# A change to a kernel

A Trainium2 kernel in raw Bass. Each change is traced through the code before it is run; then its result is given, and at the end why.

## The inputs

From the reference program:

~~~python
D_MODEL = 1024
BATCH = 1
SEQ = 512
DEPTH = 1
CHUNK = 64
Q_BLOCK = 128
FOX_HEADS = 8
FOX_HEAD_DIM = 64
FOX_WIDTH = FOX_HEADS * FOX_HEAD_DIM
DIFF_HEADS = 4
DIFF_HEAD_DIM = 64
DIFF_V_DIM = 2 * DIFF_HEAD_DIM
DIFF_WIDTH = DIFF_HEADS * DIFF_V_DIM
N_BRANCH = 2
IN_COLS = 3 * FOX_WIDTH + FOX_HEADS + 3 * DIFF_WIDTH + N_BRANCH * D_MODEL
N_GROUPS = 4
EXPERTS_PER_GROUP = 8
N_EXPERTS = N_GROUPS * EXPERTS_PER_GROUP
TOP_K_EXPERT = 2
D_EXPERT = D_MODEL // 2
MOE_BLOCK = 128
EPS = 1e-6
MIX_WIDTH = D_MODEL
NSA_WIDTH = MIX_WIDTH // 2
NSA_HEAD_DIM = 64
NSA_HEADS = NSA_WIDTH // NSA_HEAD_DIM
NSA_KV_HEADS = 2
NSA_GROUP = NSA_HEADS // NSA_KV_HEADS
NSA_KV_WIDTH = NSA_KV_HEADS * NSA_HEAD_DIM
CMP_STRIDE = 16
CMP_BLOCK = 2 * CMP_STRIDE
CMP_HIDDEN = 4 * NSA_HEAD_DIM
SEL_BLOCK = 64
N_SELECT = 16
WINDOW = 512
FORCED_SCORE = 1.0e4
MLSTM_WIDTH = MIX_WIDTH - NSA_WIDTH
MLSTM_HEADS = 4
MLSTM_V_DIM = MLSTM_WIDTH // MLSTM_HEADS
MLSTM_QK_DIM = MLSTM_V_DIM // 2
def setup_inputs(seed=0):
    out = dict(first_inputs(seed))
    for name, value in second_inputs(seed + 1).items():
        if name != "x":
            out[name + "_2"] = value
    return out
def setup_inputs(seed=0):
    import zlib
    import numpy as np
    out = dict(_drawn_inputs(seed))
    spreads = {}
    factors = {'lam_q1': 8.0,
     'g_subln': 2.99,
     'b_group': 6.534,
     'b_expert': 4.48,
     'g_final': 3.643,
     'cmp_pos_k_2': 64.0,
     'cmp_pos_v_2': 7.589,
     'conv_b_2': 6.98,
     'mlstm_norm_2': 3.799,
     'mix_norm_post_2': 3.595,
     'xattn_norm_pre_2': 4.37,
     'mem_norm_2': 2.757,
     'xattn_norm_post_2': 16.22,
     'ffn_norm_pre_2': 12.398,
     'ffn_norm_post_2': 24.637}
    for name, (base, spread) in spreads.items():
        noise = np.random.default_rng([zlib.crc32(name.encode()), seed]).standard_normal(out[name].shape)
        drawn = base * np.exp(spread * noise) if base else spread * noise
        out[name] = __import__('jax').numpy.asarray(drawn.astype(out[name].dtype))
    for name, factor in factors.items():
        out[name] = (out[name] * factor).astype(out[name].dtype)
    return out
~~~

## The kernel

This version passes the check below. Parts that the changes do not touch are left out, as marked.

~~~python
from contextlib import ExitStack
from itertools import chain
import numpy as np
import concourse.bass as bass
from concourse import mybir
F32 = mybir.dt.float32
FR = mybir.dt.float32r
U32 = mybir.dt.uint32
ALU = mybir.AluOpType
ACT = mybir.ActivationFunctionType
AX = mybir.AxisListType.X
# ... lines 12 to 18 stand in the diff
KC = 4096
NA = 12352
PCOL = {}
# ... lines 22 to 26 left out
        PCOL[name] = (at, at + n)
        at += n
    return at
NPAR = param_layout()
# ... lines 31 to 43 left out
class Signals:
# ... lines 45 to 50 left out
    def sem(self, name):
        if name not in self.sems:
            self.sems[name] = self.ctx.enter_context(self.nc.semaphore(name.replace(" ", "_")))
        return self.sems[name]
    def of(self, eng):
        def done(name, *events, by=1):
# ... lines 57 to 60 left out
            return self.sem(name), by
# ... lines 62 to 79 left out
    def ends(self, stage):
        return [("end", stage, e) for e in ("pe", "ve", "se", "ge") if ("end", stage, e) in self.table]
def build(nc, io):
    with ExitStack() as ctx:
        S = Signals(nc, ctx)
        def sb(name, cols, parts=128, dt=F32):
            return ctx.enter_context(nc.sbuf_tensor(name, [parts, cols], dt))
# ... lines 87 to 91 left out
        ring0 = sb("ring0", 2 * KC)
        arena, arena_r = both("arena", KC + NA)
        Sf, Sr = both("split", 8192)
        Hf, Hr = both("h", 8192)
        OT, OTr = both("ot", 4096)
        junk = sb("junk", 2048)
        con = sb("con", NCON)
        par = sb("par", NPAR)
# ... lines 100 to 102 left out
        idx = sb("idx", 64, dt=U32)
        eidu = sb("eidu", NEX + 1, dt=U32)
        idxx = sb("idxx", 2 * NEX, dt=U32)
        PS = [ctx.enter_context(nc.psum_tensor(f"ps{i}", [128, 512], F32)) for i in range(8)]
        smat = [0]
        def small(n):
# ... lines 109 to 118 left out
        def carve(at, n):
            assert at + n <= NA, (at, n)
            return arena[:, KC + at:KC + at + n]
# ... lines 122 to 124 left out
        def thirds(ap, k):
            return ap.rearrange("p (k n) -> p k n", k=k)
        ident, ones = C("ident"), C("ones")
# ... lines 128 to 131 left out
        sw_hi, sw_lo = OTr[:, 3072:3360], OTr[:, 3360:3648]
        halves = [junk[:, 0:1024], junk[:, 1024:2048]]
# ... lines 134 to 144 stand in the diff
        def dense(job, name, c0, n, kc=8, k0=0, mode="F", group=None):
            e = len(entries)
# ... lines 147 to 155 left out
            src = io[name][k0 * 128:(k0 + kc) * 128, c0:c0 + n].rearrange("(k p) n -> p k n", p=128)
# ... lines 157 to 164 left out
        for h in range(2):
            dense(f"wo{h}", "w_o", 512 * h, 512, mode="T", group="g")
# ... lines 167 to 176 stand in the diff
        dense("cs", W2, 512, 512, group="n")
        dense("wn", W2, 1024, 256, group="n")
# ... lines 179 to 192 left out
        for c in range(6):
            n = 512 if c < 5 else 256
            dense(f"fg{c}", "w_gate_up_2", 512 * c, n, group="u")
# ... lines 196 to 202 stand in the diff
                more_first = len(place)
                place += extra_places
            if c == jobs["w1"][31]:
                lent_away = True
            if c == og_entry:
                lent_away, lent_back = False, len(place)
                place.append(2)
            if len(place) < len(entries) and not (place[c] in extra_places and len(place) >= moe_end) \
# ... lines 211 to 216 stand in the diff
            e, ks, cs, _, _ = pieces[p]
            kc, n = ks.stop - ks.start, cs.stop - cs.start
# ... lines 219 to 232 left out
        rows = carve(10240, 1024)
# ... lines 234 to 241 left out
        def carve_r(at, n):
            return arena_r[:, KC + at:KC + at + n]
# ... lines 244 to 271 left out
        w36, b36 = carve(7168, 288), carve(7456, 36)
        R = [7500]
# ... lines 274 to 280 left out
        def Cr(name):
            a, b = DCOL[name]
# ... lines 283 to 292 stand in the diff
        m1, m2, p32, ed = v3(1), v3(1), v3(32), v3(1)
        O8, e8, W8, rk8, q8 = v3(32, 8), v3(1, 8), v3(1, 8), v3(1, 8), v3(32, 8)
        O1, O2, wa, wb = O8[:, 0:4, :], O8[:, 4:8, :], W8[:, 0:4, :], W8[:, 4:8, :]
        Cn, Ck5 = v3(32, 5), v3(32, 5)
        Ck, cnt = Ck5[:, 0:4, :], Ck5[:, 4, :]
        B8 = rt(8 * 64).rearrange("p (t w n) -> p t w n", t=8, w=2)
        R8 = v3(CAP, 8)
        ex, t32, exs, cin = rt(32), rt(32), rt(32), rt(32)
        eid = rt(NEX + 1)
# ... lines 302 to 307 stand in the diff
            return ap[:, 0:n].rearrange("p (o n) -> p o n", o=1).broadcast_to([128, m, n])
# ... lines 309 to 359 left out
        def program(live):
# ... lines 361 to 364 left out
            def take(*key, hold=False, banks=None):
                banks = banks or pool[0]
                n = turn.get(banks, 0)
                while banks[n % len(banks)] in held:
                    n += 1
                turn[banks] = n + 1
                b = banks[n % len(banks)]
                if holder[b] is not None:
                    for w in pe_at(("free",) + holder[b]):
                        te.wait_ge(*w)
                holder[b], where[key] = key, b
                if hold:
                    held.add(b)
                return PS[b]
            def give(*key):
                held.discard(where[key])
            def bank(*key):
                return PS[where[key]]
            def mm(out, lhsT, rhs, start, stop):
                return te.matmul(out, lhsT, rhs, start=start, stop=stop)
            def mm3(out, lhsT, rhs, start, stop):
                (ah, al), (bh, bl) = lhsT, rhs
                mm(out, ah, bh, start, False)
                mm(out, ah, bl, False, False)
                return mm(out, al, bh, False, stop)
            own = [0, 0]
            def vstep(ins, *events):
                own[0] += 1
                ins.then_inc(*ve_done("vector step", ("vstep", own[0]), *events))
                for w in ve_at(("vstep", own[0])):
                    ve.wait_ge(*w)
# ... lines 396 to 410 left out
            def sp_load(e):
                view, src = entries[e]
                sp.dma_start(view(SLOT[place[e]]), src).then_inc(
                    *sp_done(f"weights in place {place[e]}", ("load", e), by=16))
# ... lines 415 to 496 left out
            def go(beats, n):
                for _ in range(n):
                    next(beats, None)
            def go_on(beats):
                for _ in beats:
                    pass
# ... lines 503 to 590 left out
                    it.then_inc(*pe_done("tiles turned", ("turned", nm, t, half)))
# ... lines 592 to 629 left out
                        *ve_done("tiles gained", ("gained", nm, t, half), ("free", "norm", nm, t, half)))
# ... lines 631 to 643 left out
            def se_small(src, n, name):
                se.copy(sw_hi[:, 0:n], src).then_inc(*se_done("small weights high", ("small high", name)))
            def ve_small(src, n, name):
                for w in ve_at(("small high", name)):
                    ve.wait_ge(*w)
                ve.tensor_tensor(sw_lo[:, 0:n], src, sw_hi[:, 0:n].bitcast(F32), ALU.subtract).then_inc(
                    *ve_done("small weights low", ("small", name)))
# ... lines 651 to 1058 left out
            def se_fox():
# ... lines 1060 to 1063 left out
                for part, u in steps(32, 2, 3, True):
# ... lines 1065 to 1076 left out
                    elif part == "E" and i == 3 and h % 4 == 3:
                        for w in se_at(("mixed", "ft", u)):
                            se.wait_ge(*w)
                        se.copy(fqT[:, h // 2, :], bank("fo", h // 2)[:, :]).then_inc(
# ... lines 1081 to 1137 left out
            def ge_gates():
# ... lines 1139 to 1142 left out
                for half in range(2):
                    for c in range(4 * half, 4 * half + 4):
                        for w in ge_at(("branch", "a", half, c % 4), ("branch", "b", half, c % 4)):
                            ge.wait_ge(*w)
                        ge.tensor_tensor(gaT[:, c, :], gaT[:, c, :], gbT[:, c, :], ALU.add).then_inc(
# ... lines 1148 to 1160 left out
            def ve_wo():
                for half in range(2):
                    def add(t):
# ... lines 1164 to 1166 left out
                        ve.tensor_tensor(xs, xs, bank(f"wo{half}", t)[:, :], ALU.add).then_inc(
# ... lines 1168 to 1170 left out
            def sp_first():
# ... lines 1172 to 1176 left out
                for t in range(4):
                    sp.dma_start(X3[:, t, :], io["x"][128 * t:128 * t + 128, :]).then_inc(
                        *sp_done(f"x tile {t}", ("x back", t), by=16))
                sp.dma_start(rc, io["rcon"]).then_inc(*sp_done("routing constants", ("rc",), by=16))
# ... lines 1181 to 1186 stand in the diff
                if task[0] == "flip" and task[2]:
                    t = task[1]
                    return ([t - 1] if t else []) + ([3] if t == 3 else [])
                return []
            def pe_router():
                for task in norm_tasks(4):
                    pe_norm("g_moe", *task)
                    for t in logits_after(task):
                        ps = take("logits", t)
                        for w in pe_at(("small", "36"), ("normlow", "g_moe", t, 0), ("normlow", "g_moe", t, 1)):
# ... lines 1197 to 1203 stand in the diff
                for w in pe_at(("rc",), ("Cn",)):
                    te.wait_ge(*w)
# ... lines 1206 to 1208 left out
                it.then_inc(*pe_done("ranks", ("ranks",)))
# ... lines 1210 to 1212 left out
                for n in range(8):
                    it = mm(ps[0:CAP, 0:64], R8[:, n, :], B8[:, n, :, :], n == 0, n == 7)
                it.then_inc(*pe_done("ranks", ("idx sum",)))
# ... lines 1216 to 1228 stand in the diff
            def ge_router():
                for w in ge_at(*S.ends("wo")):
                    ge.wait_ge(*w)
                for i in range(2):
                    ge.memset(XG[i], 0.0).then_inc(*ge_done("gather places cleared", ("cleared", i)))
# ... lines 1234 to 1236 left out
            def ve_onehot(dst, src, mx, n, mn):
# ... lines 1238 to 1240 left out
                vstep(ve.tensor_reduce(mn, dst, AX, ALU.min))
                vstep(ve.tensor_tensor(dst, io_b, mn.broadcast_to([128, 4, n]), ALU.is_equal))
# ... lines 1243 to 1249 stand in the diff
                        for w in ve_at(("logits", t)):
                            ve.wait_ge(*w)
                        vstep(ve.tensor_tensor(L[:, t, :], bank("logits", t)[:, 0:36], b36, ALU.add),
                              ("free", "logits", t))
# ... lines 1254 to 1286 left out
                vstep(ve.tensor_copy(Ck5, bank("ranks")[:, 0:160].rearrange("p (t n) -> p t n", t=5)),
                      ("free", "ranks"))
# ... lines 1289 to 1295 left out
                vstep(ve.tensor_scalar(idx[0:CAP, :], bank("idx")[0:CAP, 0:64], 8192.0, None, ALU.add),
                      ("idx",), ("free", "idx"))
            def sp_router():
                for t in range(4):
                    for w in sp_at(("normed", "g_moe", t)):
# ... lines 1301 to 1310 stand in the diff
                ge.indirect_dma_start(out=XG[b % 2][0:CAP, :], out_offset=None, in_=hd,
# ... lines 1312 to 1318 stand in the diff
                        te.wait_ge(*w)
                    for k in range(4):
                        kk = 4 * half + k
# ... lines 1322 to 1328 stand in the diff
                    gain = par[:, ga + 4 * half:ga + 4 * half + 4].rearrange("p (k o) -> p k o", o=1)\
                        .broadcast_to([128, 4, CAP])
                    for w in ve_at(("xt", b, half), *after):
                        ve.wait_ge(*w)
# ... lines 1333 to 1339 stand in the diff
                    for s in pe_at(("xd", b, 0), ("xd", b, 1), ready[w]):
                        te.wait_ge(*s)
                    for c in range(4):
                        for k in range(8):
# ... lines 1344 to 1362 stand in the diff
                    for s in pe_at(("hid", b), ready):
                        te.wait_ge(*s)
                    for k in range(4):
# ... lines 1366 to 1377 stand in the diff
                    *ve_done(f"{sig}vector copies", ("y", b, 1), ("free", "down", b, 1)))
            def ge_scatter(b, sig):
                for w in ge_at(("y", b, 0), ("y", b, 1)):
                    ge.wait_ge(*w)
                ge.indirect_dma_start(out=yd, out_offset=bass.IndirectOffsetOnAxis(ap=places(b, 1), axis=0),
                                      in_=YO[b % 2][0:CAP, :], in_offset=None, bounds_check=1023,
                                      oob_is_err=False).then_inc(
# ... lines 1385 to 1478 stand in the diff
                for b in range(32):
                    sp_used(entry_of(b, 0), entry_of(b, 1))
# ... lines 1481 to 1487 stand in the diff
                    eng.wait_ge(*w)
# ... lines 1489 to 1497 left out
            def xtake(*key):
# ... lines 1499 to 1503 left out
                xheld[b], where[key] = key, b
# ... lines 1505 to 1526 stand in the diff
                def body(b):
                    ge_gather(b, "x ", [("xt", b - 2, 1)] if b > 33 else [])
                    ge_scatter(b, "x ")
                    if b == NBLK - 1:
                        for w in ge_at(("out", b - 1), ("out", b)):
                            ge.wait_ge(*w)
                        ge.memset(XG[0][0:1, 0:1], 0.0).then_inc(*ge_done("x rows all out", ("xall",)))
                    S.close("ge", f"x {b - 32}")
                extra(ge, ge_at, body)
            def sp_extra():
                def body(b):
                    for w in range(3):
# ... lines 1539 to 1544 left out
                        src = io[name][bass.ds(e, 1), :, :] if live else io[name][0:1, :, :]
                        sp.dma_start(XW[w], src.rearrange("e (k p) n -> p (e k) n", p=128)).then_inc(
                            *sp_done(f"x weights {w}", ("xload", b, w), by=16))
                extra(sp, sp_at, body)
            def sp_combine():
                for w in sp_at(*S.ends("experts"), *EXPERTS_DONE):
                    sp.wait_ge(*w)
                sp.dma_start(gfin, io["g_final"].partition_broadcast(128)).then_inc(
# ... lines 1553 to 1597 left out
            def pe_X(job, kinds, base):
                c0 = base
                for p in jobs[job]:
                    hi, lo = piece(p)
                    for c in range(2):
                        ms = slice(128 * c, 128 * c + 128)
                        for t in range(4 if kinds[c0 + c - base] == "T" else 1):
# ... lines 1605 to 1616 left out
                            it.then_inc(*pe_done("products", ("prod X", c0 + c, t), *used))
                    c0 += 2
            def split_evac(at, eng, done, g, c, key, dst, src):
# ... lines 1620 to 1622 left out
                it.then_inc(*done("vector copies" if g == 0 else "scalar copies", (key, g), ("free", "X", c, 0)))
            def X_evacs(eng, at, done, lead, g):
# ... lines 1625 to 1629 left out
                for c, kdst, vdst in ((2, kS, vS), (4, kW, vW)):
# ... lines 1631 to 1634 left out
                    for t in range(g, 4, 2):
# ... lines 1636 to 1639 left out
                        it.then_inc(*done("vector copies" if g == 0 else "scalar copies", (f"values{c}", t),
# ... lines 1641 to 2546 left out
        S.table, S.live = S.fresh, True
# ... lines 2548 to 2601 left out
    par = np.concatenate([
        cols(g["g_mix"]), cols(g["b_gate"]), cols(g["g_subln"]), cols(g["g_moe"]), cols(g["mix_norm_pre_2"]),
        cols(g["xattn_norm_pre_2"]), cols(g["mem_norm_2"]), cols(g["ffn_norm_pre_2"]), cols(g["mlstm_norm_2"]),
        cols(g["conv_b_2"]), cw, cols(g["cmp_pos_k_2"]), cols(g["cmp_pos_v_2"]), rows(g["b_fgate"]), rows(gb2[0]),
        rows(gb2[1])], 1)
    w2 = g["w_in_2"][0]
# ... lines 2608 to 2625 left out
def kernel(**inputs):
# ... lines 2627 to 2629 left out
    arrays, io = {}, {}
    for name, a in host_arrays(inputs).items():
        arrays[f"in_{name}"] = a
        io[name] = nc.dram_tensor(f"in_{name}", a.shape, mybir.dt.from_np(a.dtype), kind="ExternalInput").ap()
    io["out"] = nc.dram_tensor("out_0", (512, 1024), F32, kind="ExternalOutput").ap()
    io["hd"] = nc.dram_tensor("hd", (512, 1024), F32, kind="Internal").ap()
    io["yd"] = nc.dram_tensor("yd", (1024, 1024), F32, kind="Internal").ap()
    io["vd"] = nc.dram_tensor("vd", (8, 128, 1024), F32, kind="Internal").ap()
# ... lines 2638 to 2640 left out
~~~

## The check

Each version is built for the chip and then run in the instruction-level simulator with its race detector on. The run must end, and the outputs must be finite and agree with the reference within bounds. A version can fail by a data race, a semaphore race, a deadlock, NaN or inf, wrong values, a read of memory that it has not written, or a refusal by the build. The simulator fills memory that was never written with NaN and refuses most reads of bytes that still belong to an earlier tile. The race detector takes semaphore waits and drains, with what follows from them, as order. Queue order serves between TensorE's matmuls and transposes, except in the row-tile case below; on another engine it does not order a compute instruction's write after an earlier compute instruction's read, whatever the distance. It also counts as data races, when nothing orders them, two engines on one PSUM bank and 32-partition quadrant, reads included; two matmuls from different row tiles of one tiling mode into one bank and quadrant; and two Pool instructions in which different Q7 cores both read or both write the same 16 partitions, the cores being counted from each operand's start partition. A wait on an engine's compute instruction covers its earlier compute instructions. Most reads of SBUF or PSUM bytes last written under another tensor's name are refused, padding included.

## Change 1, to the kernel above

~~~diff
--- before.py
+++ after.py
@@ -12,7 +12,7 @@
 NEG = -1.0e30
 EPS = 1e-6
 LAM_INIT = 0.8 - 0.6
-CAP = 80
+CAP = 64
 NEX = 1024 // (CAP + 1)
 NLIM = -(-512 // CAP) - 1
 NBLK = 32 + NEX
@@ -134,11 +134,13 @@
         TQ = [tq[:, 0:512], tq[:, 512:1024]]
         CELL = [cells[:, 8 * i:8 * i + 8] for i in range(8)]
         PIECE = [(Sr[:, 4096 * i:4096 * i + 2048], Sr[:, 4096 * i + 2048:4096 * i + 4096]) for i in range(2)]
-        SLOT = [ring0[:, 0:KC], ring0[:, KC:2 * KC], arena[:, 0:KC], Sf[:, 0:KC], Sf[:, KC:2 * KC],
-                Hf[:, 0:KC], Hf[:, KC:2 * KC]]
+        SLOT = [ring0[:, 0:KC], ring0[:, KC:2 * KC], arena[:, 0:KC], OT[:, 0:KC]]
+        EPIECE = PIECE + [(Hr[:, 4096 * i:4096 * i + 2048], Hr[:, 4096 * i + 2048:4096 * i + 4096]) for i in range(2)]
         entries, pieces, jobs = [], [], {}
         def kview(kc, n):
             return lambda ap: ap[:, 0:kc * n].rearrange("p (k n) -> p k n", k=kc)
+        def flat(ap):
+            return ap[:, 0:KC]
         def entry(name, view, src):
             jobs.setdefault(name, []).append(len(entries))
             entries.append((view, src))
@@ -167,10 +169,10 @@
         moe_begin = len(entries)
         for b in range(32):
             for n in ("w1", "w3"):
-                entry(n, kview(8, 512), io[n][b].rearrange("(k p) n -> p k n", p=128))
+                entry(n, flat, io[n][b].rearrange("(p k) n -> p (k n)", k=8))
             if b:
-                entry("w2", kview(4, 1024), io["w2"][b - 1].rearrange("(k p) n -> p k n", p=128))
-        entry("w2", kview(4, 1024), io["w2"][31].rearrange("(k p) n -> p k n", p=128))
+                entry("w2", flat, io["w2"][b - 1].rearrange("(p k) n -> p (k n)", k=4))
+        entry("w2", flat, io["w2"][31].rearrange("(p k) n -> p (k n)", k=4))
         moe_end = len(entries)
         W2 = "w_in_2"
         dense("nq", W2, 0, 512, group="n")
@@ -196,7 +198,7 @@
             dense(f"fu{c}", "w_gate_up_2", 2816 + 512 * c, n, group="u")
         for c in range(6):
             dense(f"fd{c}", "w_down_2", 0, 1024, kc=4 if c < 5 else 2, k0=4 * c, mode="T", group="u")
-        place, follows, extra_places = [0, 1, 2], {}, range(3, 7)
+        place, follows, extra_places = [0, 1, 2], {}, range(3, 4)
         lent_away = False
         for c in range(len(entries)):
             if c == moe_begin:
@@ -211,6 +213,11 @@
                     and not (place[c] == 2 and lent_away):
                 follows[c] = len(place)
                 place.append(place[c])
+        expert_pieces = []
+        for b in range(33):
+            expert_pieces += [(w, b, m) for w in range(2) for m in range(2)] if b < 32 else []
+            expert_pieces += [(2, b - 1, m) for m in range(2)] if b else []
+        piece_at = {p: q for q, p in enumerate(expert_pieces)}
         def loaded(e):
             return entries[e][0](SLOT[place[e]])
         def piece(p):
@@ -283,10 +290,19 @@
             return rc[:, a:b]
         hd, yd = io["hd"], io["yd"]
         XG = [carve(1024 * i, 1024) for i in range(2)]
-        XT = [carve(2048 + 768 * i, 768) for i in range(2)]
-        HID = [carve(3584 + 384 * i, 384) for i in range(2)]
-        HDT = [carve(4352 + 384 * i, 384) for i in range(2)]
-        YO = [carve(5120 + 1024 * i, 1024) for i in range(2)]
+        YO = halves
+        xt_f = thirds(carve(2048, 512), 8)
+        XT2 = [thirds(carve_r(2560 + 1024 * i, 1024), 8) for i in range(2)]
+        GP, UP = [carve(4608 + 512 * i, 512) for i in range(2)], carve(5632, 512)
+        gate_h, hid_f = carve(6144, 256), carve(6400, 256)
+        hid2 = (carve_r(6656, 256), carve_r(6912, 256))
+        sw36 = (carve_r(10800, 288), carve_r(11100, 288))
+        fold = carve(11400, 64)
+        gain_moe = sb("gain_moe", 8)[:, :]
+        XT = [carve(2048 + 512 * i, 512) for i in range(2)]
+        HID = [carve(3584 + 256 * i, 256) for i in range(2)]
+        HDT = [carve(4352 + 256 * i, 256) for i in range(2)]
+        XSLOT = [Sf[:, 0:KC], Sf[:, KC:2 * KC], Hf[:, 0:KC]]
         L = rt(144).rearrange("p (t n) -> p t n", t=4)
         gm, ohg, gx, gs, gw, mg = v3(1), v3(4), v3(4), v3(1), v3(1), v3(1)
         pen, e32 = v3(4), v3(32)
@@ -302,6 +318,7 @@
         xs8, bb8, tb8, t8, rr8 = (v3(1, 8) for _ in range(5))
         OX = v3(NEX, 8)
         BX = rt(8 * 2 * NEX).rearrange("p (t w n) -> p t w n", t=8, w=2)
+        assert R[0] <= 10800
         iota, iotam = Cr("iota"), Cr("iotam")
         vals = [Cr(n).rearrange("p (t o) -> p t o", o=1) for n in ("val1", "val2")]
         def row_of(ap, n, m):
@@ -1181,6 +1198,13 @@
                 sp.dma_start(w36, io["w36"]).then_inc(*sp_done("router weights", ("w36",), by=16))
                 sp.dma_start(b36, io["b36"].partition_broadcast(128)).then_inc(
                     *sp_done("router biases", ("b36",), by=16))
+                for e in range(more_first, more_first + len(extra_places)):
+                    sp_load(e)
+                for c in range(8):
+                    a, _ = PCOL["g_moe"]
+                    src = bass.AP(io["par"].tensor, io["par"].offset + a + c, [[8 * NPAR, 16], [NPAR, 8]])
+                    sp.dma_start(gain_moe[16 * c:16 * c + 16, :], src, allow_slow_non_contiguous=True).then_inc(
+                        *sp_done("expert gains", ("gain_moe",), by=16))
                 sp_used_jobs("wo0", "wo1")
             XADD = [("xadd", t) for t in range(4)]
             def logits_after(task):
@@ -1197,7 +1221,7 @@
                             te.wait_ge(*w)
                         for k in range(8):
                             it = mm3(ps[:, 0:36], [a[:, k, 128 * t:128 * t + 128] for a in H2],
-                                     [a[:, 36 * k:36 * k + 36] for a in (sw_hi, sw_lo)], k == 0, k == 7)
+                                     [a[:, 36 * k:36 * k + 36] for a in sw36], k == 0, k == 7)
                         it.then_inc(*pe_done("products", ("logits", t)))
                 S.close("pe", "router")
                 ps = take("ranks")
@@ -1216,13 +1240,15 @@
             def se_router():
                 for w in se_at(("w36",), *XADD, *S.ends("wo")):
                     se.wait_ge(*w)
-                se_small(w36, 288, "36")
+                se.copy(sw36[0], w36).then_inc(*se_done("small weights high", ("small high", "36")))
                 for task in norm_tasks(4):
                     se_norm("g_moe", X3, 4, H2, *task)
                 S.close("se", "router")
                 for w in se_at(("gx",)):
                     se.wait_ge(*w)
                 se.activation(gx, gx, ACT.Exp).then_inc(*se_done("powers", ("gx exp",)))
+                se_ehigh(0)
+                se_ehigh(1)
                 for w in se_at(("ed",)):
                     se.wait_ge(*w)
                 se.activation(ed, ed, ACT.Exp).then_inc(*se_done("powers", ("ed exp",)))
@@ -1243,7 +1269,12 @@
             def ve_router():
                 for w in ve_at(*S.ends("wo"), ("w36",), ("b36",)):
                     ve.wait_ge(*w)
-                ve_small(w36, 288, "36")
+                for w in ve_at(("small high", "36")):
+                    ve.wait_ge(*w)
+                ve.tensor_tensor(sw36[1], w36, sw36[0].bitcast(F32), ALU.subtract).then_inc(
+                    *ve_done("small weights low", ("small", "36")))
+                ve.tensor_tensor(fold, ident[:, 0:64], ident[:, 64:128], ALU.add).then_inc(
+                    *ve_done("folding matrix", ("fold matrix",)))
                 for task in norm_tasks(4):
                     ve_norm("g_moe", X3, 4, H2, *task, stored="stored")
                     for t in logits_after(task):
@@ -1301,10 +1332,6 @@
                         sp.wait_ge(*w)
                     sp.dma_start(hd[128 * t:128 * t + 128, :], halves[t % 2]).then_inc(
                         *sp_done(f"rows stored {t}", ("stored", t), by=16))
-                for w in sp_at(*S.ends("router")):
-                    sp.wait_ge(*w)
-                for e in range(more_first, more_first + len(extra_places)):
-                    sp_load(e)
             def ge_gather(b, x_sem, after):
                 for w in ge_at(*after):
                     ge.wait_ge(*w)
@@ -1312,7 +1339,7 @@
                                       in_offset=bass.IndirectOffsetOnAxis(ap=places(b, 0), axis=0),
                                       bounds_check=511, oob_is_err=False).then_inc(
                     *ge_done(f"{x_sem}rows in place {b % 2}", ("rows", b), by=16))
-            def pe_rows(b, take_, sig):
+            def x_pe_rows(b, take_, sig):
                 for half in range(2):
                     ps = take_("xt", b, half)
                     for w in pe_at(("rows", b)):
@@ -1322,7 +1349,7 @@
                         it = te.transpose(ps[:, CAP * k:CAP * k + CAP], XG[b % 2][0:CAP, 128 * kk:128 * kk + 128],
                                           ident[0:CAP, 0:CAP])
                     it.then_inc(*pe_done(f"{sig}rows turned", ("xt", b, half)))
-            def ve_rows(b, sig, after):
+            def x_ve_rows(b, sig, after):
                 ga = PCOL["g_moe"][0]
                 xt = thirds(XT[b % 2][:, 0:8 * CAP], 8)
                 for half in range(2):
@@ -1333,7 +1360,7 @@
                     ve.tensor_tensor(xt[:, 4 * half:4 * half + 4, :], thirds(bank("xt", b, half)[:, 0:4 * CAP], 4),
                                      gain, ALU.mult).then_inc(
                         *ve_done(f"{sig}rows gained", ("xd", b, half), ("free", "xt", b, half)))
-            def pe_up(b, take_, sig, W, ready, used):
+            def x_pe_up(b, take_, sig, W, ready, used):
                 xt = thirds(XT[b % 2][:, 0:8 * CAP], 8)
                 for w in range(2):
                     ps = take_("up", b, w)
@@ -1344,19 +1371,19 @@
                             it = mm(ps[:, c * CAP:(c + 1) * CAP], W[w][:, k, 128 * c:128 * c + 128], xt[:, k, :],
                                     k == 0, k == 7)
                     it.then_inc(*pe_done(f"{sig}expert products", ("up", b, w), used[w]))
-            def se_up(b, sig, after):
+            def x_se_up(b, sig, after):
                 m = 4 * CAP
                 for w in se_at(("up", b, 0), *after):
                     se.wait_ge(*w)
                 se.activation(HID[b % 2][:, 0:m], bank("up", b, 0)[:, 0:m], ACT.Silu).then_inc(
                     *se_done(f"{sig}gates", ("silu", b), ("free", "up", b, 0)))
-            def ve_up(b, sig, after):
+            def x_ve_up(b, sig, after):
                 m = 4 * CAP
                 for w in ve_at(("silu", b), ("up", b, 1), *after):
                     ve.wait_ge(*w)
                 ve.tensor_tensor(HDT[b % 2][:, 0:m], HID[b % 2][:, 0:m], bank("up", b, 1)[:, 0:m], ALU.mult).then_inc(
                     *ve_done(f"{sig}hidden", ("hid", b), ("free", "up", b, 1)))
-            def pe_down(b, take_, sig, W, ready, used):
+            def x_pe_down(b, take_, sig, W, ready, used):
                 h = HDT[b % 2]
                 for half in range(2):
                     ps = take_("down", b, half)
@@ -1366,12 +1393,12 @@
                         it = mm(ps[0:CAP, :], h[:, k * CAP:(k + 1) * CAP], W[:, k, 512 * half:512 * half + 512],
                                 k == 0, k == 3)
                     it.then_inc(*pe_done(f"{sig}expert rows", ("down", b, half), *([used] if half else [])))
-            def se_down(b, sig, after):
+            def x_se_down(b, sig, after):
                 for w in se_at(("down", b, 0), *after):
                     se.wait_ge(*w)
                 se.copy(YO[b % 2][0:CAP, 0:512], bank("down", b, 0)[0:CAP, :]).then_inc(
                     *se_done(f"{sig}scalar copies", ("y", b, 0), ("free", "down", b, 0)))
-            def ve_down(b, sig, after):
+            def x_ve_down(b, sig, after):
                 for w in ve_at(("down", b, 1), *after):
                     ve.wait_ge(*w)
                 ve.tensor_copy(YO[b % 2][0:CAP, 512:1024], bank("down", b, 1)[0:CAP, :]).then_inc(
@@ -1385,94 +1412,232 @@
                     *ge_done(f"{sig}rows out {b % 2}", ("out", b), by=16))
             def entry_of(b, w):
                 return jobs[("w1", "w3", "w2")[w]][b]
+            def halves_of(w, m):
+                return slice(2048 * m, 2048 * m + 2048)
+            def epiece(w, b, m):
+                k, n = (2, 1024) if w == 2 else (4, 512)
+                return [thirds(a, k) for a in EPIECE[piece_at[w, b, m] % 4]]
+            def low_by_pool(q):
+                w, _, m = expert_pieces[q]
+                return q < 2 or (w == 2 and m == 1)
+            def se_ehigh(q):
+                if q >= len(expert_pieces):
+                    return
+                w, b, m = expert_pieces[q]
+                e = entry_of(b, w)
+                first = S.ends("wo") if q < 2 else [("logits", 3)]
+                for s in se_at(("load", e), *([("epiece used", q - 4)] if q > 3 else first)):
+                    se.wait_ge(*s)
+                se.copy(EPIECE[q % 4][0], loaded(e)[:, halves_of(w, m)]).then_inc(
+                    *se_done("expert weights high", ("ehigh", q)))
+            def ve_elow(q):
+                if q >= len(expert_pieces) or low_by_pool(q):
+                    return
+                w, b, m = expert_pieces[q]
+                e, (hi, lo) = entry_of(b, w), EPIECE[q % 4]
+                for s in ve_at(("ehigh", q)):
+                    ve.wait_ge(*s)
+                ve.tensor_tensor(lo, loaded(e)[:, halves_of(w, m)], hi.bitcast(F32), ALU.subtract).then_inc(
+                    *ve_done("expert weights low", ("elow", q), ("entry used", e)))
+            def ge_elow(q):
+                if q >= len(expert_pieces) or not low_by_pool(q):
+                    return
+                w, b, m = expert_pieces[q]
+                e, (hi, lo) = entry_of(b, w), EPIECE[q % 4]
+                for s in ge_at(("ehigh", q)):
+                    ge.wait_ge(*s)
+                ge.tensor_tensor(lo, loaded(e)[:, halves_of(w, m)], hi.bitcast(F32), ALU.subtract).then_inc(
+                    *ge_done("expert weights low by pool", ("elow", q), ("entry used", e)))
+            def pe_rows(b):
+                ps = take("ert", b)
+                for w in pe_at(("rows", b)):
+                    te.wait_ge(*w)
+                for k in range(8):
+                    it = te.transpose(ps[:, CAP * k:CAP * k + CAP], XG[b % 2][0:CAP, k:1024:8], ident[0:CAP, 0:CAP])
+                it.then_inc(*pe_done("rows turned", ("ert", b)))
+            def ve_rows(b):
+                gain = gain_moe.rearrange("p (k o) -> p k o", o=1).broadcast_to([128, 8, CAP])
+                for w in ve_at(("ert", b), ("gain_moe",), *([("xlow", b - 1)] if b else [])):
+                    ve.wait_ge(*w)
+                ve.tensor_tensor(xt_f, thirds(bank("ert", b)[:, :], 8), gain, ALU.mult).then_inc(
+                    *ve_done("rows gained", ("xgain", b), ("free", "ert", b)))
+                hi = XT2[b % 2][:, :, 0:CAP]
+                for w in ve_at(("xhigh", b)):
+                    ve.wait_ge(*w)
+                ve.tensor_tensor(XT2[b % 2][:, :, CAP:2 * CAP], xt_f, hi.bitcast(F32), ALU.subtract).then_inc(
+                    *ve_done("rows low", ("xlow", b)))
+            def se_rows(b):
+                for w in se_at(("xgain", b), *([("up", b - 2, 1)] if b > 1 else [])):
+                    se.wait_ge(*w)
+                se.copy(XT2[b % 2][:, :, 0:CAP], xt_f).then_inc(*se_done("rows high", ("xhigh", b)))
+            def pe_up(b, w):
+                ps = take("up", b, w)
+                for s in pe_at(("xlow", b)):
+                    te.wait_ge(*s)
+                for m in range(2):
+                    q = piece_at[w, b, m]
+                    hi, lo = epiece(w, b, m)
+                    for s in pe_at(("elow", q)):
+                        te.wait_ge(*s)
+                    for k in range(4):
+                        x = XT2[b % 2][:, 4 * m + k, :]
+                        mm(ps[:, :], x, hi[:, k, :], m == k == 0, False)
+                        it = mm(ps[:, :], x, lo[:, k, :], False, m == 1 and k == 3)
+                    it.then_inc(*pe_done("expert products", ("epiece used", q), *([("up", b, w)] if m else [])))
+            def pe_fold(b):
+                ps = take("fold", b)
+                for s in pe_at(("g", b), ("u", b), ("fold matrix",)):
+                    te.wait_ge(*s)
+                for n, src in enumerate((GP[b % 2], UP)):
+                    for k in range(4):
+                        it = mm(ps[:, 256 * n + CAP * k:256 * n + CAP * k + CAP], src[:, k:512:4], fold, True, True)
+                it.then_inc(*pe_done("hidden turned", ("fold", b)))
+            def se_gate_rows(b):
+                for w in se_at(("up", b, 0), *([("fold", b - 2)] if b > 1 else [])):
+                    se.wait_ge(*w)
+                se.copy(GP[b % 2], bank("up", b, 0)[:, :]).then_inc(
+                    *se_done("gate rows", ("g", b), ("free", "up", b, 0)))
+            def ve_up_rows(b):
+                for w in ve_at(("up", b, 1), *([("fold", b - 1)] if b else [])):
+                    ve.wait_ge(*w)
+                ve.tensor_copy(UP, bank("up", b, 1)[:, :]).then_inc(*ve_done("up rows", ("u", b), ("free", "up", b, 1)))
+            def se_hidden(b):
+                for w in se_at(("fold", b), *([("hid", b - 1)] if b else [])):
+                    se.wait_ge(*w)
+                se.activation(gate_h, bank("fold", b)[:, 0:256], ACT.Silu).then_inc(*se_done("gates", ("silu", b)))
+                for w in se_at(("hid", b), *([("down", b - 1, 1)] if b else [])):
+                    se.wait_ge(*w)
+                se.copy(hid2[0], hid_f).then_inc(*se_done("hidden high", ("hhigh", b)))
+            def ve_hidden(b):
+                for w in ve_at(("silu", b), ("fold", b), *([("hlow", b - 1)] if b else [])):
+                    ve.wait_ge(*w)
+                ve.tensor_tensor(hid_f, gate_h, bank("fold", b)[:, 256:512], ALU.mult).then_inc(
+                    *ve_done("hidden", ("hid", b), ("free", "fold", b)))
+                for w in ve_at(("hhigh", b)):
+                    ve.wait_ge(*w)
+                ve.tensor_tensor(hid2[1], hid_f, hid2[0].bitcast(F32), ALU.subtract).then_inc(
+                    *ve_done("hidden low", ("hlow", b)))
+            def pe_down(b):
+                ps = [take("down", b, half) for half in range(2)]
+                for s in pe_at(("hlow", b)):
+                    te.wait_ge(*s)
+                for m in range(2):
+                    q = piece_at[2, b, m]
+                    hi, lo = epiece(2, b, m)
+                    for s in pe_at(("elow", q)):
+                        te.wait_ge(*s)
+                    for half in range(2):
+                        hs = slice(512 * half, 512 * half + 512)
+                        for k in range(2):
+                            h = [a[:, CAP * (2 * m + k):CAP * (2 * m + k) + CAP] for a in hid2]
+                            it = mm3(ps[half][0:CAP, :], h, (hi[:, k, hs], lo[:, k, hs]), m == k == 0, m == k == 1)
+                        used = [("epiece used", q)] if half else []
+                        if m:
+                            it.then_inc(*pe_done("expert products", ("down", b, half), *used))
+                        elif half:
+                            it.then_inc(*pe_done("expert products", *used))
+            def se_down(b):
+                for w in se_at(("down", b, 0), *([("out", b - 2)] if b > 1 else [])):
+                    se.wait_ge(*w)
+                se.copy(YO[b % 2][0:CAP, 0:512], bank("down", b, 0)[0:CAP, :]).then_inc(
+                    *se_done("scalar copies", ("y", b, 0), ("free", "down", b, 0)))
+            def ve_down(b):
+                for w in ve_at(("down", b, 1), *([("out", b - 2)] if b > 1 else [])):
+                    ve.wait_ge(*w)
+                ve.tensor_copy(YO[b % 2][0:CAP, 512:1024], bank("down", b, 1)[0:CAP, :]).then_inc(
+                    *ve_done("vector copies", ("y", b, 1), ("free", "down", b, 1)))
             def pe_experts():
-                pe_rows(0, take, "")
-                for b in range(32):
-                    if b == 16:
-                        ps = take("extra idx")
-                        for w in pe_at(("BX",)):
-                            te.wait_ge(*w)
-                        for n in range(8):
-                            it = mm(ps[0:CAP, 0:2 * NEX], R8[:, n, :], BX[:, n, :, :], n == 0, n == 7)
-                        it.then_inc(*pe_done("ranks", ("extra sum",)))
-                    es = [entry_of(b, w) for w in range(2)]
-                    pe_up(b, take, "", [loaded(e) for e in es], [("load", e) for e in es],
-                          [("entry used", e) for e in es])
-                    if b + 1 < 32:
-                        pe_rows(b + 1, take, "")
+                pe_rows(0)
+                for b in range(33):
+                    if b < 32:
+                        pe_up(b, 0)
                     if b:
-                        e = entry_of(b - 1, 2)
-                        pe_down(b - 1, take, "", loaded(e), ("load", e), ("entry used", e))
-                e = entry_of(31, 2)
-                pe_down(31, take, "", loaded(e), ("load", e), ("entry used", e))
+                        pe_fold(b - 1)
+                    if b < 31:
+                        pe_rows(b + 1)
+                    if b < 32:
+                        pe_up(b, 1)
+                    if b:
+                        pe_down(b - 1)
+                ps = take("extra idx")
+                for w in pe_at(("BX",)):
+                    te.wait_ge(*w)
+                for n in range(8):
+                    it = mm(ps[0:CAP, 0:2 * NEX], R8[:, n, :], BX[:, n, :, :], n == 0, n == 7)
+                it.then_inc(*pe_done("ranks", ("extra sum",)))
                 S.close("pe", "experts")
             def ve_experts():
-                ve_rows(0, "", [])
-                for b in range(32):
-                    if b == 16:
-                        ve_extra_places()
-                    ve_up(b, "", [("down", b - 2, 1)] if b > 1 else [])
-                    if b + 1 < 32:
-                        ve_rows(b + 1, "", [("up", b - 1, 1)] if b else [])
+                places_ = ve_extra_places()
+                ve_elow(2)
+                ve_rows(0)
+                ve_elow(3)
+                q = 4
+                for b in range(33):
+                    if b < 32:
+                        ve_elow(q)
+                        ve_elow(q + 1)
+                        q += 2
                     if b:
-                        ve_down(b - 1, "", [("out", b - 3)] if b > 2 else [])
-                ve_down(31, "", [("out", 29)])
+                        ve_hidden(b - 1)
+                    if b < 31:
+                        ve_rows(b + 1)
+                    if b < 32:
+                        ve_elow(q)
+                        ve_up_rows(b)
+                        ve_elow(q + 1)
+                        q += 2
+                    if b:
+                        ve_elow(q)
+                        ve_down(b - 1)
+                        ve_elow(q + 1)
+                        q += 2
+                    if 2 <= b < 30:
+                        go(places_, 1)
+                go_on(places_)
                 S.close("ve", "experts")
-            def ve_extra_places():
-                vstep(ve.tensor_scalar(ex, cnt, CAP + 0.5, None, ALU.is_ge))
-                for m in range(2, NLIM + 1):
-                    vstep(ve.tensor_scalar(t32, cnt, CAP * m + 0.5, None, ALU.is_ge))
-                    vstep(ve.tensor_tensor(ex, ex, t32, ALU.add))
-                vstep(ve.memset(t32, 0.0))
-                vstep(ve.tensor_tensor_scan(cin, ex, t32, 0.0, ALU.add, ALU.add))
-                vstep(ve.tensor_tensor(exs, cin, ex, ALU.subtract))
-                for j in range(NEX):
-                    vstep(ve.tensor_scalar(t32, cin, j + 0.5, None, ALU.is_lt))
-                    vstep(ve.tensor_reduce(eid[:, j:j + 1], t32, AX, ALU.add))
-                vstep(ve.tensor_scalar(eid[:, 0:NEX], eid[:, 0:NEX], 31.0, None, ALU.min))
-                vstep(ve.tensor_copy(eid[:, NEX:NEX + 1], cin[:, 31:32]))
-                vstep(ve.tensor_copy(eidu[:, :], eid))
-                exb = exs.rearrange("p (o n) -> p o n", o=1).broadcast_to([128, 8, 32])
-                vstep(ve.tensor_tensor(q8, O8, exb, ALU.mult))
-                vstep(ve.tensor_reduce(xs8, q8, AX, ALU.add))
-                vstep(ve.tensor_scalar(bb8, rk8, CAP - 0.5, None, ALU.is_ge))
-                vstep(ve.tensor_copy(tb8, bb8))
-                for m in range(2, NLIM + 1):
-                    vstep(ve.tensor_scalar(t8, rk8, CAP * m - 0.5, None, ALU.is_ge))
-                    vstep(ve.tensor_tensor(bb8, bb8, t8, ALU.add))
-                vstep(ve.tensor_scalar(rr8, bb8, -float(CAP), None, ALU.mult))
-                vstep(ve.tensor_tensor(rr8, rr8, rk8, ALU.add))
-                vstep(ve.tensor_tensor(bb8, bb8, xs8, ALU.add))
-                vstep(ve.tensor_tensor(bb8, bb8, tb8, ALU.mult))
-                vstep(ve.tensor_scalar(bb8, bb8, -1.0, None, ALU.add))
-                for w in ve_at(("idx sum",)):
-                    ve.wait_ge(*w)
-                vstep(ve.tensor_tensor(R8, row_of(iota, CAP, 8), rr8.broadcast_to([128, 8, CAP]), ALU.is_equal))
-                vstep(ve.tensor_tensor(OX, row_of(iota, NEX, 8), bb8.broadcast_to([128, 8, NEX]), ALU.is_equal))
-                ve.tensor_tensor(BX[:, :, 0, :], OX, vals[0].broadcast_to([128, 8, NEX]), ALU.mult)
-                vstep(ve.tensor_tensor(BX[:, :, 1, :], OX, vals[1].broadcast_to([128, 8, NEX]), ALU.mult), ("BX",))
-                for w in ve_at(("extra sum",)):
-                    ve.wait_ge(*w)
-                vstep(ve.tensor_scalar(idxx[0:CAP, :], bank("extra idx")[0:CAP, 0:2 * NEX], 8192.0, None, ALU.add),
-                      ("extra idx",), ("free", "extra idx"))
             def se_experts():
-                for b in range(32):
-                    se_up(b, "", [("hid", b - 2)] if b > 1 else [])
+                se_ehigh(2)
+                se_ehigh(3)
+                se_rows(0)
+                q = 4
+                for b in range(33):
+                    if b < 32:
+                        se_ehigh(q)
+                        se_ehigh(q + 1)
+                        q += 2
                     if b:
-                        se_down(b - 1, "", [("out", b - 3)] if b > 2 else [])
-                se_down(31, "", [("out", 29)])
+                        se_hidden(b - 1)
+                    if b < 32:
+                        se_gate_rows(b)
+                    if b < 31:
+                        se_rows(b + 1)
+                    if b < 32:
+                        se_ehigh(q)
+                        se_ehigh(q + 1)
+                        q += 2
+                    if b:
+                        se_ehigh(q)
+                        se_down(b - 1)
+                        se_ehigh(q + 1)
+                        q += 2
                 S.close("se", "experts")
             def ge_experts():
+                ge_elow(0)
+                ge_elow(1)
                 for w in ge_at(("idx",), *[("stored", t) for t in range(4)], ("cleared", 0), ("cleared", 1)):
                     ge.wait_ge(*w)
                 ge_gather(0, "", [])
                 ge_gather(1, "", [])
-                for b in range(32):
-                    if b + 2 < 32:
-                        ge_gather(b + 2, "", [("xt", b, 1)])
+                q = 4
+                for b in range(33):
+                    if b < 30:
+                        ge_gather(b + 2, "", [("ert", b)])
+                    n = 2 * (b > 0) + 4 * (b < 32)
+                    for p in range(q, q + n):
+                        ge_elow(p)
+                    q += n
                     if b:
                         ge_scatter(b - 1, "")
-                ge_scatter(31, "")
                 for w in ge_at(("out", 30), ("out", 31)):
                     ge.wait_ge(*w)
             def sp_experts():
@@ -1481,7 +1646,50 @@
                     if b:
                         sp_used(entry_of(b - 1, 2))
                 sp_used(entry_of(31, 2))
-            XW = [kview(8, 512)(SLOT[3]), kview(8, 512)(SLOT[4]), kview(4, 1024)(SLOT[5])]
+            def ve_extra_places():
+                vstep(ve.tensor_scalar(ex, cnt, CAP + 0.5, None, ALU.is_ge))
+                for m in range(2, NLIM + 1):
+                    vstep(ve.tensor_scalar(t32, cnt, CAP * m + 0.5, None, ALU.is_ge))
+                    vstep(ve.tensor_tensor(ex, ex, t32, ALU.add))
+                yield True
+                vstep(ve.memset(t32, 0.0))
+                vstep(ve.tensor_tensor_scan(cin, ex, t32, 0.0, ALU.add, ALU.add))
+                vstep(ve.tensor_tensor(exs, cin, ex, ALU.subtract))
+                for j in range(NEX):
+                    vstep(ve.tensor_scalar(t32, cin, j + 0.5, None, ALU.is_lt))
+                    vstep(ve.tensor_reduce(eid[:, j:j + 1], t32, AX, ALU.add))
+                    yield True
+                vstep(ve.tensor_scalar(eid[:, 0:NEX], eid[:, 0:NEX], 31.0, None, ALU.min))
+                vstep(ve.tensor_copy(eid[:, NEX:NEX + 1], cin[:, 31:32]))
+                vstep(ve.tensor_copy(eidu[:, :], eid))
+                yield True
+                exb = exs.rearrange("p (o n) -> p o n", o=1).broadcast_to([128, 8, 32])
+                vstep(ve.tensor_tensor(q8, O8, exb, ALU.mult))
+                vstep(ve.tensor_reduce(xs8, q8, AX, ALU.add))
+                vstep(ve.tensor_scalar(bb8, rk8, CAP - 0.5, None, ALU.is_ge))
+                vstep(ve.tensor_copy(tb8, bb8))
+                yield True
+                for m in range(2, NLIM + 1):
+                    vstep(ve.tensor_scalar(t8, rk8, CAP * m - 0.5, None, ALU.is_ge))
+                    vstep(ve.tensor_tensor(bb8, bb8, t8, ALU.add))
+                yield True
+                vstep(ve.tensor_scalar(rr8, bb8, -float(CAP), None, ALU.mult))
+                vstep(ve.tensor_tensor(rr8, rr8, rk8, ALU.add))
+                vstep(ve.tensor_tensor(bb8, bb8, xs8, ALU.add))
+                vstep(ve.tensor_tensor(bb8, bb8, tb8, ALU.mult))
+                vstep(ve.tensor_scalar(bb8, bb8, -1.0, None, ALU.add))
+                for w in ve_at(("idx sum",)):
+                    ve.wait_ge(*w)
+                vstep(ve.tensor_tensor(R8, row_of(iota, CAP, 8), rr8.broadcast_to([128, 8, CAP]), ALU.is_equal))
+                vstep(ve.tensor_tensor(OX, row_of(iota, NEX, 8), bb8.broadcast_to([128, 8, NEX]), ALU.is_equal))
+                ve.tensor_tensor(BX[:, :, 0, :], OX, vals[0].broadcast_to([128, 8, NEX]), ALU.mult)
+                vstep(ve.tensor_tensor(BX[:, :, 1, :], OX, vals[1].broadcast_to([128, 8, NEX]), ALU.mult), ("BX",))
+                yield True
+                for w in ve_at(("extra sum",)):
+                    ve.wait_ge(*w)
+                vstep(ve.tensor_scalar(idxx[0:CAP, :], bank("extra idx")[0:CAP, 0:2 * NEX], 8192.0, None, ALU.add),
+                      ("extra idx",), ("free", "extra idx"))
+            XW = [kview(8, 512)(XSLOT[0]), kview(8, 512)(XSLOT[1]), kview(4, 1024)(XSLOT[2])]
             EXPERTS_DONE = [("out", 30), ("out", 31), ("extra idx",)]
             def extra(eng, at, body):
                 for w in at(*S.ends("experts"), *EXPERTS_DONE):
@@ -1505,22 +1713,22 @@
                 return PS[b]
             def pe_extra():
                 def body(b):
-                    pe_rows(b, xtake, "x ")
-                    pe_up(b, xtake, "x ", XW, [("xload", b, 0), ("xload", b, 1)], [("xused", b, 0), ("xused", b, 1)])
-                    pe_down(b, xtake, "x ", XW[2], ("xload", b, 2), ("xused", b, 2))
+                    x_pe_rows(b, xtake, "x ")
+                    x_pe_up(b, xtake, "x ", XW, [("xload", b, 0), ("xload", b, 1)], [("xused", b, 0), ("xused", b, 1)])
+                    x_pe_down(b, xtake, "x ", XW[2], ("xload", b, 2), ("xused", b, 2))
                     S.close("pe", f"x {b - 32}")
                 extra(te, pe_at, body)
             def ve_extra():
                 def body(b):
-                    ve_rows(b, "x ", [])
-                    ve_up(b, "x ", [])
-                    ve_down(b, "x ", [("out", b - 2)] if b > 33 else [])
+                    x_ve_rows(b, "x ", [])
+                    x_ve_up(b, "x ", [])
+                    x_ve_down(b, "x ", [("out", b - 2)] if b > 33 else [])
                     S.close("ve", f"x {b - 32}")
                 extra(ve, ve_at, body)
             def se_extra():
                 def body(b):
-                    se_up(b, "x ", [("hid", b - 2)] if b > 33 else [])
-                    se_down(b, "x ", [("out", b - 2)] if b > 33 else [])
+                    x_se_up(b, "x ", [("hid", b - 2)] if b > 33 else [])
+                    x_se_down(b, "x ", [("out", b - 2)] if b > 33 else [])
                     S.close("se", f"x {b - 32}")
                 extra(se, se_at, body)
             def ge_extra():
~~~

### Trace

**Step 1. The hunks in order.**
- `CAP` 80→64 changes `NEX`, `NLIM`, `NBLK`, `R8`, `OX`, `BX`, `eid` and `idxx`.
- `SLOT` shrinks from seven places to four, the fourth in `OT`. `EPIECE` has four pieces, two in `Sr` and two in `Hr`.
- Expert entries use `flat` with "(p k) n" layouts. `extra_places` is `range(3, 4)`. `expert_pieces` and `piece_at` are new.
- New carves: `xt_f`, `XT2`, `GP`, `UP`, `gate_h`, `hid_f`, `hid2`, `sw36`, `fold`. `gain_moe` is a new tensor, and `YO` becomes `halves`.
- `sp_first` loads the extra entry and eight gain DMAs.
- The router uses `sw36`, builds `fold`, and runs `se_ehigh(0)` and `se_ehigh(1)`.
- The old block functions become `x_*`. New ones split weights and fold hi and lo rows.
- The four engine loops are rewritten. `ve_extra_places` becomes a generator, and the PE "extra idx" work moves behind the block loop.

**Step 2. Constants.** `NEX = 1024 // 65 = 15` and `NLIM = 8 - 1 = 7`. Can more than 15 extra blocks occur? An expert with n rows needs floor((n-1)/64) extras. With 1024 pairs in all the sum stays below 16, so 15 suffices. The visible `rt` and `v3` tiles add to about 2900 columns, which ends near 10400. Lines 274 to 280 are left out, but `assert R[0] <= 10800` guards `sw36` at 10800. `fold` ends at 11464, inside `NA = 12352`.

**Step 3. Places.** At `c == moe_begin` there are three places filled, so `more_first = moe_begin + 3` and one entry is added in place 3. From then on each place is refilled when its entry is used. Place 3 stops at `moe_end`, and place 2 stops at `w1[31]`. `OT` has 4096 columns, equal to `KC`. Whether `OT` is still read when `sp_first` loads it depends on lines 1172 to 1176, which are left out. The old small router weights in `OTr` are gone from the router, replaced by `sw36`.

**Step 4. Gain layout.** `cols` presumably puts feature 128c+p at column a+c, partition p; its definition is left out. The DMA to partition 16c+i, column j reads row 8i+j, column a+c: feature 128c+8i+j = 8(16c+i)+j. That matches `XG[..][0:CAP, k:1024:8]`, whose transpose puts feature 8P+k on partition P. It also matches `w1` as "(p k) n" with k=8. Eight increments of 16 all name `("gain_moe",)`, so the last one stands at 128 on that semaphore.

**Step 5. Numbers of one block.** `XT2` holds, per k, 64 hi columns and 64 lo columns, 128 in all. The up matmul therefore gives hi rows on partitions 0–63 and lo rows on 64–127. `fold` is `ident[:, 0:64] + ident[:, 64:128]`, so `src[:, k:512:4]` times `fold` gives [128, 64], with feature 4P+k on partition P. `w2` is "(p k) n" with k=4, and piece m covers k = 2m and 2m+1, as `CAP * (2 * m + k)` does. Each fold matmul starts and stops alone in its own columns. The skill's PSUM page says the first flag clears bits and not data, so earlier columns survive.

**Step 6. Piece reuse.** Does `se_ehigh(2)` overwrite `H2` under the logits matmuls? `first` is `[("logits", 3)]` for q of 2 and 3, which closes that. For q of 4 and above, `("epiece used", q - 4)` gates the high write, and the low write waits `("ehigh", q)`. Both halves of an entry signal `("entry used", e)`. For `w2` these come from VectorE and Pool. The existing `split_evac` also gives one free event from two engines, so the table seems to hold several engines per event, though its body is left out.

**Step 7. YO in `halves`.** The stores to `hd` read `halves`. The first gather waits `("stored", t)` for all t, and `down 0` follows from the gather through PE, so the write to `YO[0]` is ordered. Later blocks wait `("out", b - 2)`.

**Step 8. Small tiles.** `xt_f` is rewritten after `("xlow", b - 1)`, which itself followed `xhigh`. `UP` waits `("fold", b - 1)`, and `GP` waits `("fold", b - 2)` with two buffers. The fold bank is freed by the vector multiply, which waits `("silu", b)`, so the ScalarE read is covered.

**Step 9. The generator and its partner.** PE now runs all of `for b in range(33)` and only then `take("extra idx")`, waits `("BX",)`, and emits `("extra sum",)`. VectorE runs `if 2 <= b < 30: go(places_, 1)`, which is 28 resumptions. How many yields stand before `for w in ve_at(("extra sum",))`?
- one after the `ex` counts;
- 15 in `for j in range(NEX)`;
- one after `eidu`;
- one after `tb8`;
- one after the `bb8` loop over m;
- one after `("BX",)`.

The total is 1 + 15 + 1 + 1 + 1 + 1 = 20. Resumption 1 falls at b=2, so resumption 20 falls at b=21 and stops just after BX. Resumption 21 falls at b=22, goes past that yield, and issues `ve.wait_ge` for `("extra sum",)` there. Nothing stands between the yield after BX and that wait, and `next(beats, None)` does not stop short of it.

**Step 10. Can PE reach the sum without VectorE?** At the end of VectorE's b=22 it has handled pieces up to 139: `q` is 8 after b=0, then 8 + 22·6 = 140. It has also issued `ve_rows(23)` and `ve_up_rows(22)`. Pieces of `w1` and `w3` for block 23 are 136 to 139, so PE can run `pe_up(23, 0)`, `pe_fold(22)` and perhaps `pe_up(23, 1)`. Then `pe_down(22)` waits `("hlow", 22)`. That comes from `ve_hidden(22)`, which VectorE issues in its b=23 trip, behind the wait. PE's sum stands after ten more trips in program order. VectorE waits for PE and PE waits for VectorE.

**Step 11. Could the wait be met early?** `("extra sum",)` is a count on the PE semaphore "ranks", whose earlier increments come from "ranks" and "idx sum". The third increment is the one behind the loop, and the recorded table gives that value. The removed code had PE's sum and VectorE's places both at `b == 16`, PE not depending on later vector blocks. The new code parts the two. Nothing in the loop bounds avoids it, since 28 exceeds 20.

**Step 12. The other queues.** ScalarE stops at `("hid", 22)` in its b=23 trip. Pool stops once ehigh events or `("y", 22, 0)` fail to come. SP stops once entries are no longer used. Nothing breaks the cycle.

**Step 13. Weighing.** The layouts, folding, piece reuse and row buffers trace as sound. The early load into `OT` rests on unseen waits and is only a possible race. The cycle of steps 9 and 10 holds on every schedule: VectorE stands on the extra sum at block 22 while PE needs VectorE's hidden low part of that block. The forecast is a run that never ends.

Verdict before the run: it deadlocks (chance of passing: 4 in 100).

### Result

The version deadlocked.

~~~text
DeadlockException: Deadlock detected!
simulate(): machine quiescent with 9 timeline(s) still parked — deadlock:
  Core 0: DVE waits for PE, PE waits for DVE.
  The program has branches, so an instruction said to be still to come may never run.
  Core 0: DVE is stuck at I-13212 (TensorScalarPtr, kernel.py:1690): ranks (Sem107) is 2 and must be >= 3. PE I-5228 (Matmult, kernel.py:401) would add 1, but comes 667 instructions after I-4468, where PE is stuck.
  Core 0: PE is stuck at I-4468 (EventSemaphore, just before kernel.py:401): hidden_low (Sem133) is 22 and must be >= 23. DVE I-13221 (TensorTensor, kernel.py:1518) would add 1, but comes 5 instructions after I-13212, where DVE is stuck; 9 more instructions would add to it.
  Core 0: ACT is stuck at I-16674 (TensorCopy, kernel.py:1510): hidden (Sem132) is 22 and must be >= 23. DVE I-13219 (TensorTensor, kernel.py:1514) would add 1, but comes 4 instructions after I-13212, where DVE is stuck; 9 more instructions would add to it.
  Core 0: PL is stuck at I-18514 (EventSemaphore, just before kernel.py:1409): scalar_copies (Sem146) is 42 and must be >= 43. ACT I-16688 (TensorCopy, kernel.py:1542) would add 1, but comes 9 instructions after I-16674, where ACT is stuck; 49 more instructions would add to it.
  Core 0: SP is stuck at I-19078 (EventSemaphore, just
~~~

## Trying a fix

Steps 9 and 10 found this fault: DVE at kernel.py:1690 is resumption 21, needing `ranks` 3, while PE lacks `hidden_low` 23, which is `("hlow", 22)`. The loop may resume `places_` only 20 times; `go_on(places_)` supplies the rest.

~~~diff
--- before.py
+++ after.py
@@ -1592,5 +1592,5 @@
                         ve_elow(q + 1)
                         q += 2
-                    if 2 <= b < 30:
+                    if 2 <= b < NEX + 7:
                         go(places_, 1)
                 go_on(places_)
~~~

With NEX = 15 the guard covers blocks 2 to 21, exactly the 20 yields. The `("BX",)` writes are then issued at block 21, and the `("extra sum",)` wait only after block 32's vector work, so PE can reach its sum. The remaining risk is the tail from block 22, the extra blocks and the second layer, none of which has run, and an unseen race over `OT`. Chance of passing: 77 in 100.

The patched version passed the check.

The run confirms that the cycle is gone and that the work behind the stalled waits passes; nothing was run on a chip. The try's "none of which has run" was too broad: before the stall, block 22's up products and fold and block 23's up products had already been issued. The patch cures the fault and adds no wait. It gives up no part of the change: only the `idxx` copy moves behind VectorE's block loop. Another place to mend, not tried, is `pe_experts`, with the sum issued inside the loop at b = 22; whether the banks allow it rests on the pool in left-out lines. The forecast's doubt about `OT` rested on left-out lines.

## Why change 1 failed

The rule comes from the code: a cycle arises where each queue holds the awaited increment behind its own wait. Before the change both engines did this work at `b == 16`, PE's sum ahead of that block's products, so it needed nothing from later vector blocks. A chip with these streams would hang too (not run there). The Trainium skill's page on debugging hangs lists unsatisfiable semaphore waits as a cause.

The trace in hindsight. Steps 9, 10 and 11 decided it, and they hold. Step 12's ScalarE wait on `("hid", 22)` is also reported. Steps 3, 4 and 6 rested partly on left-out lines: the earlier reads of `OT`, the layout from `cols`, and the event table. The early load into `OT` is unchanged in the patched version, and the check found no race there. That pass likewise reports no fault in the gain layout or the two-engine events, and settles nothing about a chip.

To carry over. When work is turned into a generator spread over a loop, count the yields before each cross-engine wait against the resumptions. Then compare the trip where that wait is issued with where the other engine now signals it.
